# A change to a kernel

A Trainium2 kernel in Tile. Each change is traced through the code before it is run; then its result is given, and at the end why.

## The inputs

From the reference program:

~~~python
D_MODEL = 1024
BATCH = 1
SEQ = 512
DEPTH = 1
HEAD_DIM = 64
MOBA_HEADS = D_MODEL // 128
MOBA_WIDTH = MOBA_HEADS * HEAD_DIM
DIFF_HEADS = D_MODEL // 256
DIFF_QK_WIDTH = DIFF_HEADS * 2 * HEAD_DIM
DIFF_VDIM = 2 * HEAD_DIM
DIFF_WIDTH = DIFF_HEADS * DIFF_VDIM
MIX_WIDTH = MOBA_WIDTH + DIFF_WIDTH
IN_WIDTH = 4 * MOBA_WIDTH + 2 * DIFF_QK_WIDTH + 2 * DIFF_WIDTH
MOBA_BLOCK = 256
MOBA_TOPK = 3
MOBA_QCHUNK = 32
DIFF_QBLOCK = 128
NORM_EPS = 1e-6
NEG_INF = -1e30
D_MIX = D_MODEL
ATTN_HEADS = (D_MIX // 2) // HEAD_DIM
ATTN_DIM = ATTN_HEADS * HEAD_DIM
CONV_DIM = D_MIX - ATTN_DIM
CONV_K = 3
IDX_HEADS = 8
IDX_DIM = 64
IDX_SCALE = (IDX_DIM ** -0.5) * (IDX_HEADS ** -0.5)
TOPK_KEYS_MAX = 256
QUERY_BLOCK = 128
ROPE_THETA = 500000.0
ROPE_DIM = HEAD_DIM // 4
N_EXPERTS = 64
TOP_K_EXPERTS = 8
EXPERT_DIM = 256
SHARED_DIM = 256
ROUTED_SCALE = 2.5
DISPATCH_BLOCK = 128
EPS = 1e-6
IN_COLS = sum(IN_SPLITS)
_drawn_inputs = setup_inputs
def setup_inputs(seed=0):
    out = dict(first_inputs(seed))
    for name, value in second_inputs(seed + 1).items():
        if name != "x":
            out[name + "_2"] = value
    return out
def setup_inputs(seed=0):
    import zlib
    import numpy as np
    out = dict(_drawn_inputs(seed))
    spreads = {}
    factors = {'moba_q_norm': 5.265,
     'moba_k_norm': 5.834,
     'diff_q_norm': 3.587,
     'diff_k_norm': 3.969,
     'lambda_q2': 4.835,
     'lambda_k2': 6.013,
     'diff_subln': 3.134,
     'norm1_g_2': 2.971,
     'q_norm_g_2': 37.983,
     'k_norm_g_2': 42.063,
     'kidx_norm_g_2': 30.119,
     'lambda_q1': 4.805,
     'lambda_k1': 6.612,
     'norm2_g_2': 8.0,
     'router_bias_2': 8.0}
    for name, (base, spread) in spreads.items():
        noise = np.random.default_rng([zlib.crc32(name.encode()), seed]).standard_normal(out[name].shape)
        drawn = base * np.exp(spread * noise) if base else spread * noise
        out[name] = __import__('jax').numpy.asarray(drawn.astype(out[name].dtype))
    for name, factor in factors.items():
        out[name] = (out[name] * factor).astype(out[name].dtype)
    return out
~~~

## The kernel

This version passes the check below. Parts that the changes do not touch are left out, as marked.

~~~python
import math
from contextlib import ExitStack
import numpy as np
import concourse.bass as bass
import concourse.tile as tile
from concourse import mybir
F32 = mybir.dt.float32
F32R = mybir.dt.float32r
I32 = mybir.dt.int32
BF16 = mybir.dt.bfloat16
ET = mybir.EngineType
AF = mybir.ActivationFunctionType
# ... lines 13 to 22 left out
class K:
    def __init__(self, ctx, tc, A, out, taps=None):
# ... lines 25 to 27 left out
        self.RA, self.RB, self.TL, self.only2 = 3, 2, 4, False
        self.R = self.RA + self.RB
# ... lines 30 to 32 left out
    def rsqrt(self, y, a, n, name="rs"):
        V = self.nc.vector
        sh = self.small.tile([128, n], I32, name=name + "_i")
        t = self.small.tile([128, n], F32, name=name + "_t")
        V.tensor_scalar(sh, a.bitcast(I32), 1, None, op0=OP.logical_shift_right)
        V.tensor_scalar(y.bitcast(I32), sh, -1.0, float(0x5F3759DF), op0=OP.mult, op1=OP.add)
# ... lines 39 to 56 left out
    def proj_nat(self, xh, xl, pieces, ncol=512, acc=None, quarters=range(4), first=None):
        nc = self.nc
        acc = acc or [self.ps.tile([128, 512], F32, name="acc", bufs=4) for _ in range(NT)]
        for q in quarters:
            hi, lo = first if first and q == 0 else self.wsplit(pieces, ncol, q)
            self.pump(self.rate)
            for t in range(NT):
                ts = slice(t * 128, (t + 1) * 128)
# ... lines 65 to 70 left out
    def proj_T(self, xh, xl, pieces, ncol=512):
        nc = self.nc
        ne = -(-ncol // 128)
        acc = [self.ps.tile([128, 512], F32, name="acc", bufs=4) for _ in range(ne)]
        for q in range(4):
            hi, lo = self.wsplit(pieces, ncol, q)
            self.pump(self.rate)
            for e in range(ne):
                m = min(128, ncol - e * 128)
                es = slice(e * 128, e * 128 + m)
# ... lines 81 to 94 left out
    def scale_rows(self, dst, src, r):
        nc = self.nc
        for cs in (slice(0, 512), slice(512, D)):
# ... lines 98 to 118 left out
    def qk_norm(self, acc, parts, name, rope=None, row=None):
# ... lines 120 to 167 left out
    def stack(self, qn, nq, nk, first=0):
        nc, big = self.nc, self.big
        qs, ks, kl = [], [], []
        for j in range((nq + nk) // 2):
# ... lines 172 to 183 left out
            else:
                k = big.tile([128, 2, 512], F32R, name="kT", bufs=2)
                l = big.tile([64, 2, 512], F32R, name="kX", bufs=2)
                for h in range(2):
                    at, other = slice(h * 64, (h + 1) * 64), slice((1 - h) * 64, (2 - h) * 64)
# ... lines 189 to 194 left out
    def softmax_rows(self, i, qT, kT, kX, bias, P):
# ... lines 196 to 198 left out
        qs = slice(i * 128, (i + 1) * 128)
# ... lines 200 to 240 left out
    def consts(self):
        nc, ctx, tc, A = self.nc, self.ctx, self.tc, self.A
        c = self.c = ctx.enter_context(tc.tile_pool(name="consts", bufs=1))
        self.ps1 = ExitStack()
        self.ps = self.ps1.enter_context(tc.tile_pool(name="ps", bufs=1, space=PSUM, reuse_waits="tile"))
# ... lines 246 to 269 left out
    def block1(self):
# ... lines 271 to 282 left out
        for cs in (slice(0, 512), slice(512, D)):
# ... lines 284 to 291 left out
        self.bg, self.rate = [], 1
        moT = self.b1b.tile([128, 4, 512], F32, name="moT", bufs=1)
        don = self.b1b.tile([128, NT, 4, 128], F32, name="don", bufs=1)
        def tables():
# ... lines 296 to 318 left out
            self.bg = [self.ada_gen(j) for j in range(6)]
# ... lines 320 to 330 left out
        def moba_unit(u, V, acc=None):
            acc = acc or self.proj_nat(hh, hl, pq(0, u))
            qn = self.qk_norm(acc, [(slice(0, 4), gm, True), (slice(4, 8), None, True)], "m", row=(self.rx, self.rx2))
# ... lines 334 to 341 left out
        def diff_unit(u, V):
            acc = self.proj_nat(hh, hl, pq(4 * H, u))
            qn = self.qk_norm(acc, [(slice(0, 4), gd, True), (slice(4, 8), None, True)], "d", row=(self.rx, self.rx2))
# ... lines 345 to 368 left out
        acc = None
        with self.tc.manual_schedule(engines={ET.Activation}):
# ... lines 371 to 389 left out
        acc = self.proj_T(hh, hl, [(w, 7 * H, 512)])
# ... lines 391 to 394 left out
        acc = self.proj_T(hh, hl, [(w, 3 * H, 512)])
# ... lines 396 to 413 left out
    def block1_out(self):
# ... lines 415 to 429 left out
        for cb in range(2):
            acc = self.proj_nat(mh, ml, [(A["w_out"][0], cb * 512, 512)])
            for t in range(NT):
                v = self.x1[:, t, cb * 512:(cb + 1) * 512]
# ... lines 434 to 443 left out
    def ada_gen(self, j):
        nc, A = self.nc, self.A
        w = A["w_ada_2"][0]
        for hb in range(2):
# ... lines 448 to 451 left out
            for k in range(0, NK, 2):
# ... lines 453 to 457 left out
                yield
# ... lines 459 to 466 left out
        yield
    def pump(self, n=1):
        for _ in range(n):
            while self.bg:
                try:
                    next(self.bg[0])
                    break
                except StopIteration:
                    self.bg.pop(0)
# ... lines 476 to 501 left out
    def block2_in(self):
        nc, A = self.nc, self.A
        n1 = self.cols(A["norm1_g_2"][0], "n1")
        while len(self.ada) < 3:
            self.pump()
# ... lines 507 to 518 left out
    def block2(self):
# ... lines 520 to 528 left out
        acc = self.proj_T(hh, hl, [(w, KI, 72)], 72)
# ... lines 530 to 558 left out
        acc = self.proj_nat(hh, hl, [(w, QI, 512)])
        qn = self.qk_norm(acc, [(slice(0, 8), None, False)], "i", rope=True)
# ... lines 561 to 583 left out
        def topk():
# ... lines 585 to 588 left out
            yield
            for rd in range(16):
                for i in (1, 2, 3):
# ... lines 592 to 594 left out
                    yield
# ... lines 596 to 598 left out
            yield
        self.bg.insert(0, topk())
# ... lines 601 to 605 left out
        def unit_qk(u):
            acc = self.proj_nat(hh, hl, pq(u))
            qn = self.qk_norm(acc, [(slice(0, 4), gq, True), (slice(4, 8), gk, True)], "a", rope=True)
# ... lines 609 to 613 left out
        acc = self.proj_nat(hh, hl, [(w, V0, 512)])
# ... lines 615 to 631 left out
        while self.bg and len(self.ada) < 6:
            self.pump()
# ... lines 634 to 636 left out
        acc = self.proj_T(hh, hl, [(w, BG, 512)])
# ... lines 638 to 645 left out
        acc = self.proj_nat(mh, ml, [(A["w_out_2"][0], 0, 512)], quarters=range(2))
# ... lines 647 to 649 left out
    def block2_out(self):
        nc, A = self.nc, self.A
        mh, ml, acc = self.mix
        x2 = self.x2
        g1 = self.big.tile([128, D], F32, name="gate1")
        for cb in range(2):
            piece = [(A["w_out_2"][0], cb * 512, 512)]
            acc = self.proj_nat(mh, ml, piece) if cb else self.proj_nat(mh, ml, piece, acc=acc, quarters=range(2, 4))
            cs = slice(cb * 512, (cb + 1) * 512)
            if cb == 0:
# ... lines 660 to 664 left out
            for t in range(NT):
# ... lines 666 to 669 left out
                nc.scalar.activation(sq, x2[:, t, cs], AF.Square, accum_out=self.ssq[:, cb, t:t + 1])
# ... lines 671 to 763 left out
    def bank(self, name, i=0):
        return self.fixed(self.ps2, name, i, {"p1": 2, "y": 4}.get(name, 1), [128, 512])
    def xg(self, e):
        return self.fixed(self.px, "xg", e, self.LA + 1, [128, 16, 128])
    def w13(self, e):
        return self.fixed(self.rp if e % self.R < self.RA else self.rpb[e % self.R], "w13_", e, self.R, [128, 2, NK, 256])
    def w2t(self, e):
        return self.fixed(self.rp if e % self.R < self.RA else self.rpb[e % self.R] if e % self.R == self.RA else self.rpd, "w2t_", e, self.R, [128, 2, D])
    def load_static(self):
        nc, A = self.nc, self.A
        for e in range(self.RA):
            for j, name in enumerate(("w1_2", "w3_2")):
                nc.sync.dma_start(self.w13(e)[:, j], A[name][0, e].rearrange("(p k) f -> p k f", k=NK))
                yield
            nc.sync.dma_start(self.w2t(e), A["w2_2"][0, e].rearrange("(k p) d -> p k d", p=128))
            yield
# ... lines 780 to 788 left out
    def load_place(self, e, part):
        nc = self.nc
        c = nc.values_load(self.clsi[0:1, e:e + 1], engines=(ET.SP,), min_val=0, max_val=len(self.ARMS) - 1,
                           skip_runtime_bounds_check_because="a sum of comparisons")
        with self.tc.If(c > 0):
            ev = nc.values_load(self.ordi[0:1, e:e + 1], engines=(ET.SP,), min_val=0, max_val=63,
# ... lines 795 to 799 left out
    def pace(self, ap):
        if len(self.loads) >= self.THR:
            self.nc.values_load(self.loads[-self.THR].bitcast(I32), engines=(ET.SP,),
# ... lines 803 to 806 left out
    def h2_rows(self, big, keep):
# ... lines 808 to 810 left out
        wrh, wrl = self.wr
        ss = self.small.tile([128, NT], F32, name="ss")
        r = self.small.tile([128, NT], F32, name="r")
        nc.vector.tensor_tensor(ss, self.ssq[:, 0], self.ssq[:, 1], op=OP.add)
        nc.vector.tensor_scalar(ss, ss, 1.0 / D, EPS, op0=OP.mult, op1=OP.add)
        self.rsqrt(r, ss, NT)
        dg = big.tile([128, NT, 128], F32, name="dg")
        for t in range(NT):
            nc.vector.tensor_scalar(dg[:, t], self.ident, r[:, t:t + 1], None, op0=OP.mult)
        hh = keep.tile([128, NK, 512], F32R, name="hh2")
        hl = keep.tile([128, NK, 512], F32R, name="hl2")
        pl = self.bank("lp")
        banks = [("p1", 0), ("p1", 1), ("pt", 0), ("y", 0), ("y", 1), ("y", 2), ("y", 3)]
        for k in range(NK + 2):
            if k in self.XR:
                t, eng = self.XR[k]
                xn = big.tile([128, D], F32, name="xn", bufs=3)
                if eng:
                    nc.scalar.activation(xn, x2[:, t], AF.Copy, scale=r[:, t:t + 1])
                else:
                    nc.gpsimd.tensor_scalar(xn, x2[:, t], r[:, t:t + 1], None, op0=OP.mult)
                nc.sync.dma_start(self.h2d[t * 128:(t + 1) * 128], xn)
            if k < NK:
                p = self.bank(*banks[k % len(banks)])
                for t in range(NT):
                    nc.tensor.matmul(p[:, t * 128:(t + 1) * 128], x2[:, t].rearrange("p (i b) -> p b i", b=NK)[:, k],
                                     dg[:, t], start=True, stop=True)
                f = big.tile([128, 512], F32, name="hTf", bufs=2)
                n2k, s2k = self.n2c[:, k:k + 1], self.s2c[:, k:k + 1]
                nc.scalar.activation(hh[:, k], p, AF.Identity, scale=n2k, bias=s2k)
                if k in self.FD:
                    nc.vector.tensor_scalar(f, p, n2k, s2k, op0=OP.mult, op1=OP.add)
                else:
                    nc.scalar.activation(f, p, AF.Identity, scale=n2k, bias=s2k)
                nc.vector.tensor_tensor(hl[:, k], f, hh.bitcast(F32)[:, k], op=OP.subtract)
            if k >= 2:
                j = k - 2
                nc.tensor.matmul(pl[:64], wrh[:, j], hh[:, j], start=(j == 0), stop=False)
                nc.tensor.matmul(pl[:64], wrl[:, j], hh[:, j], start=False, stop=False)
                nc.tensor.matmul(pl[:64], wrh[:, j], hl[:, j], start=False, stop=(j == 7))
        lt = self.keep.tile([64, 512], F32, name="lt")
        nc.scalar.activation(lt, pl[:64], AF.Sigmoid)
        self.hT = hh, hl
        return lt
    def route(self, big, lt):
        nc, V = self.nc, self.nc.vector
        self.lab("router")
# ... lines 858 to 864 stand in the diff
        V.tensor_tensor(bs, p[:, :, :64], self.rb[:, None, :].to_broadcast([128, NT, 64]), op=OP.add)
        mr = big.tile([128, NT, 64], F32, name="rmr")
        mk = big.tile([128, NT, 64], BF16, name="rmk")
        m8 = big.tile([128, NT, 8], F32, name="rm8")
        for t in range(NT):
            V.max(m8[:, t], bs[:, t])
            V.match_replace(mr[:, t], m8[:, t], bs[:, t], -3e38)
        V.tensor_tensor(mk, mr, bs, op=OP.not_equal)
        RA = self.RA
        p3 = self.bank("p1", 1).rearrange("p (t e) -> p t e", t=NT)
        self.positions(p3[:, :, :RA], mk[:, :, :RA])
        self.lab("counts")
        pc = self.bank("p1", 0)
        for t in range(NT):
            nc.tensor.matmul(pc[:, :64], self.onesb, mk[:, t], start=(t == 0), stop=(t == NT - 1))
        for t in range(NT):
            nc.tensor.matmul(pc[:64, 64:65], mk[:, t], self.onesb[:, 0:1], start=(t == 0), stop=(t == NT - 1))
        pm = self.bank("pt")
        for t in range(NT):
# ... lines 884 to 902 stand in the diff
        pg = self.bank("pt")
        for t in range(NT):
# ... lines 905 to 914 stand in the diff
        nc, V, RA = self.nc, self.nc.vector, self.RA
        ccol = cnt[:64, 64:65]
        key = big.tile([64, 64], F32, name="key")
        V.scalar_tensor_tensor(key, cnt[:64, :64], 64.0, self.iota64[:64], op0=OP.mult, op1=OP.subtract)
        kc = big.tile([64, 1], F32, name="kc")
        V.scalar_tensor_tensor(kc, ccol, 64.0, self.tcol[:64], op0=OP.mult, op1=OP.subtract)
        gtm = big.tile([64, 64], F32, name="gtm")
        gtn = big.tile([64, 64], F32, name="gtn")
        r_, n_, m_, ih, ia, u_, pl_ = [big.tile([64, 1], F32, name=f"w{i}") for i in range(7)]
        V.tensor_scalar(gtm, key, kc, None, op0=OP.is_gt)
        V.tensor_scalar(gtn, cnt[:64, :64], 0.0, None, op0=OP.is_gt)
        V.tensor_reduce(r_, gtm[:, RA:], AX.X, OP.add)
        V.tensor_reduce(n_, gtn[:, RA:], AX.X, OP.add)
        V.tensor_scalar(m_, n_, float(self.TL), 0.0, op0=OP.subtract, op1=OP.max)
        V.scalar_tensor_tensor(ih, r_, 2.0, m_, op0=OP.mult, op1=OP.is_lt)
        V.tensor_tensor(ia, r_, m_, op=OP.is_lt)
        V.scalar_tensor_tensor(u_, r_, -1.5, m_, op0=OP.mult, op1=OP.add)
        V.tensor_tensor(ia, ia, ih, op=OP.subtract)
        V.tensor_scalar(u_, u_, 2.0, -1.0, op0=OP.mult, op1=OP.add)
        V.tensor_tensor(ih, ih, r_, op=OP.mult)
        V.tensor_tensor(u_, u_, ia, op=OP.mult)
        V.scalar_tensor_tensor(u_, r_, float(RA), u_, op0=OP.add, op1=OP.add)
        V.tensor_tensor(pl_, u_, ih, op=OP.add)
        V.tensor_copy(pl_[:RA], self.tcol[:RA])
        oh = big.tile([64, 64], F32, name="oh64")
# ... lines 940 to 955 stand in the diff
        V.tensor_copy(self.ordi, pc[0:1, 192:256])
        cs_ = big.tile([1, 64], F32, name="cslot")
        V.tensor_copy(cs_, pc[0:1, 256:320])
        V.tensor_copy(self.cnti, cs_)
        self.classes(big, self.clsi[:, RA:], cs_[:, RA:])
        mn = big.tile([1, 2], F32, name="cmax")
        V.tensor_reduce(mn[:, 0:1], cs_, AX.X, OP.max)
        V.tensor_scalar(mn[:, 1:2], n_[0:1], float(RA), None, op0=OP.add)
        V.tensor_copy(self.maxn, mn)
        V.scalar_tensor_tensor(self.posm[:, :, RA:], pp[:, :, RA:64], 1.0, mkP[:, :, RA:], op0=OP.add, op1=OP.mult)
        return oh
    def gates(self, big, gT, oh):
        nc, RA = self.nc, self.RA
        self.lab("gates")
        pq = self.bank("pt").rearrange("p (t e) -> p t e", t=NT)
        for t in range(NT):
            nc.tensor.matmul(pq[:, t, :64], gT[:, t * 128:(t + 1) * 128], oh, start=True, stop=True)
        self.gate_parts(big, pq[:, :, RA:64], slice(RA, 64))
    def positions(self, out, mk):
        for t in range(NT):
            for u in range(t + 1):
                self.nc.tensor.matmul(out[:, t], self.trib if u == t else self.onesb, mk[:, u], start=(u == 0),
                                      stop=(u == t))
    def gate_parts(self, big, g, es):
        V = self.nc.vector
        n = es.stop - es.start
        for i in range(3):
            V.tensor_copy(self.rh[:, :, es, 2 + i], g)
            if i < 2:
                f = big.tile([128, NT, 64], F32, name="gsp", bufs=2)[:, :, :n]
                V.tensor_tensor(f, g, self.rh[:, :, es, 2 + i], op=OP.subtract)
                g = f
    def classes(self, big, out, cnt):
        V = self.nc.vector
        n = cnt.shape[1]
        more = big.tile([1, 64, len(self.ARMS) - 1], F32, name="more", bufs=1)[:, :n]
        cls = big.tile([1, 64], F32, name="cls", bufs=1)[:, :n]
        V.tensor_tensor(more, cnt[:, :, None].to_broadcast(list(more.shape)),
                        self.upto[:, None, :].to_broadcast(list(more.shape)), op=OP.is_gt)
        V.tensor_reduce(cls, more, AX.X, OP.add)
        V.tensor_copy(out, cls)
    def lists_a(self, cols, ws):
        for w, c in zip(ws, cols):
            o = self.fixed(self.pa, "oh", w, self.OH, [128, NT, 256], BF16)
            for t in range(NT):
                self.nc.vector.tensor_scalar(o[:, t], self.iota256, c[:, t:t + 1], None, op0=OP.is_equal)
    def lists_b(self, ws, rh):
        nc, V = self.nc, self.nc.vector
        L = self.bank("lp")[:, 0:40].rearrange("p (w b v) -> p w b v", w=4, b=2)
        for w in ws:
            o = self.fixed(self.pa, "oh", w, self.OH, None)
# ... lines 1007 to 1010 left out
    def lists_c(self, ws, tab):
        nc, V = self.nc, self.nc.vector
        W = ws.stop - ws.start
        L = self.bank("lp")[:, 0:40].rearrange("p (w b v) -> p w b v", w=4, b=2)[:, ws]
        sb = lambda name, n: self.fixed(self.pa, name, 0, 1, [128, 4, 2] + n)[:, ws]
# ... lines 1016 to 1029 left out
        V.tensor_copy(tab[128, 1], g)
    def lists_d(self, ws, tab):
        nc, V = self.nc, self.nc.vector
        W = ws.stop - ws.start
        r32, r64 = (self.fixed(self.pa, n, 0, 1, None)[:, ws] for n in ("l_r32", "l_r64"))
        P = self.bank("pt")
        p32 = P[:, 64:64 + 12 * W].rearrange("p (w b v) -> p w b v", w=W, b=2)
        p64 = P[:, 128:128 + 4 * W].rearrange("p (w b v) -> p w b v", w=W, b=2)
        nc.tensor.matmul(p32, self.sel[32], r32, start=True, stop=True)
        nc.tensor.matmul(p64, self.sel[64], r64, start=True, stop=True)
        V.tensor_scalar(tab[32, 0], p32[:, :, :, :4], 4.0, self.sub4, op0=OP.mult, op1=OP.add)
        V.tensor_copy(tab[32, 1], p32[:, :, :, 4:6])
        V.tensor_scalar(tab[64, 0], p64[:, :, :, 0], 2.0, self.sub2, op0=OP.mult, op1=OP.add)
        V.tensor_copy(tab[64, 1], p64[:, :, :, 1])
    def lists(self, c, what, ws=slice(0, 4)):
        tab = {k: v[:, 4 * c + ws.start:4 * c + ws.stop] for k, v in self.tab.items()}
        self.lab(f"lists{c}")
        for w in range(ws.start, ws.stop):
            if "a" in what:
                self.lists_a([self.posm[:, :, 4 * c + w]], [w])
            if "b" in what:
                self.lists_b([w], lambda w, t: self.rh[:, t, 4 * c + w])
        if "c" in what:
            self.lists_c(ws, tab)
        if "d" in what:
            self.lists_d(ws, tab)
    def split(self, loads, eng, times=None):
        nc, big = self.nc, self.keep
        raw = big.tile([128, 256], F32, name="wsr", bufs=6)
        hi = big.tile([128, 256], F32R, name="wsh", bufs=6)
        lo = big.tile([128, 256], F32R, name="wsl", bufs=6)
        for c0, n, ap in loads:
            nc.sync.dma_start(raw[:, c0:c0 + n], ap)
        if times is not None:
            eng.tensor_tensor(raw, raw, times, op=OP.mult)
        nc.scalar.activation(hi, raw, AF.Copy)
        eng.tensor_tensor(lo, raw, hi.bitcast(F32), op=OP.subtract)
        return hi, lo
    def shared_split(self, i):
        A = self.A
        if i < 16:
            h, k = divmod(i, NK)
            loads = [(j * 128, 128, A[n][0].rearrange("(p k) f -> p k f", k=NK)[:, k, h * 128:(h + 1) * 128])
                     for j, n in enumerate(("ws1_2", "ws3_2"))]
            times = None
        else:
            c, k = divmod(i - 16, 2)
            cs = slice(c * 256, (c + 1) * 256)
# ... lines 1078 to 1091 stand in the diff
                a = acc[2 * h + j]
# ... lines 1093 to 1127 stand in the diff
        for s in range(sum(arm) // 32):
            self.nc.gpsimd.indirect_dma_start(
                out=st["xg"][:, s], out_offset=None, in_=h2v,
                in_offset=bass.IndirectOffsetOnAxis(ap=st["tab"][32, 0][:, s // 4, s % 4:s % 4 + 1], axis=0),
                bounds_check=4 * T - 1, oob_is_err=False)
    def turn(self, st, arm):
        for s in range(sum(arm) // 32):
            self.nc.vector.transpose(st["xT"][:, :, s * 32:(s + 1) * 32],
                                     st["xg"][:, s].rearrange("p (j k) -> p k j", j=32))
    def scale(self, st, arm):
        for k in range(NK if arm else 0):
            x = st["xT"][:, k, :sum(arm)]
            self.nc.scalar.activation(x, x, AF.Identity, scale=self.n2c[:, k:k + 1], bias=self.s2c[:, k:k + 1])
    def first(self, st, arm):
        nc, xT, w13 = self.nc, st["xT"], st["w13"]
        p = [self.bank("p1", j) for j in range(2)]
        if not arm:
            return
        if arm[0] < 128:
            S = arm[0] // 32
            for s in range(S):
                for k in range(NK):
                    for q in range(4):
                        nc.tensor.matmul(p[0][q * 32:(q + 1) * 32, s * 128:(s + 1) * 128], xT[:, k, s * 32:(s + 1) * 32],
                                         w13[:, :, k].rearrange("p j (c q i) -> p q j c i", c=2, q=4)[:, q],
                                         start=(k == 0), stop=(k == NK - 1))
            pv = p[0][:, :S * 128].rearrange("p (s j f) -> p j s f", s=S, j=2)
            h = st["h"][:, :S * 64]
            hv = h.rearrange("p (s f) -> p s f", s=S)
            nc.scalar.activation(hv, pv[:, 0], AF.Silu)
            nc.vector.tensor_tensor(hv, pv[:, 1], hv, op=OP.mult)
            for s in range(S):
                nc.vector.transpose(st["hT"][:, :, s * 32:(s + 1) * 32],
                                    h[:, s * 64:(s + 1) * 64].rearrange("p (c i) -> p c i", c=2))
            return
        n = sum(arm)
        for j in range(2):
            for f in range(2):
                for k in range(NK):
                    nc.tensor.matmul(p[j][:, f * n:(f + 1) * n], w13[:, j, k, f * 128:(f + 1) * 128], xT[:, k, :n],
                                     start=(k == 0), stop=(k == NK - 1))
            pv = p[j][:, :2 * n].rearrange("p (f n) -> p f n", f=2)
            h = st["hT"][:, :, :n]
            if j == 0:
                nc.scalar.activation(h, pv, AF.Silu)
            else:
                nc.vector.tensor_tensor(h, pv, h, op=OP.mult)
    def second(self, st, arm):
        nc, tc, hT, w2t = self.nc, self.tc, st["hT"], st["w2t"]
        prev, bank = [], 0
        for b, v in enumerate(arm):
# ... lines 1179 to 1187 left out
            for o in range(0, w, 512):
                y = self.bank("y", bank)
                bank += 1
# ... lines 1191 to 1194 left out
                nc.vector.scalar_tensor_tensor(ys[:, o:o + ww], y[:, :ww], gate,
                                               self.g2[v][:, o:o + ww], op0=OP.mult, op1=OP.mult)
            if prev:
                nc.gpsimd.memset(self.fixed(self.pa, "spacer", 0, 1, [1, 1]), 0.0)
            s = nc.gpsimd.indirect_dma_start(
                out=self.accd.rearrange("t (a f) -> (t a) f", a=m),
                out_offset=bass.IndirectOffsetOnAxis(ap=ix, axis=0),
                in_=ys[:, :w], in_offset=None, compute_op=OP.add,
                bounds_check=m * T - 1, oob_is_err=False)
            for o in prev:
                tc.declare_no_dep(s.ins, o.ins, reason="an expert has a token once")
            prev.append(s)
    def rows(self, e):
        return self.xg(e).rearrange("p (s a) b -> p s (a b)", s=8)
    def tiles(self, e):
        fixed, pa, pb = self.fixed, self.pa, self.pbs[e % 2]
        return {"w13": self.w13(e), "w2t": self.w2t(e),
                "xT": fixed(pb, "xT", e, 2, [128, NK, 256]),
                "h": fixed(pb, "h", e, 2, [128, 128]),
                "hT": fixed(pa, "hT", e, 2, [128, 2, 256]),
                "ys": lambda: [fixed(self.pd, "ys", 2 * e + b, self.YS, [128, D]) for b in range(2)] + [fixed(self.pd, "yt", 0, 1, [128, 256])]}
    def arms(self, e, engines):
        for i in self.tc.Switch({g: self.st[e]["c"] for g in engines}, len(self.ARMS)):
            yield self.ARMS[i]
    def make(self, i):
        self.lab(f"make{i}")
        st = self.st[i] = {"tab": {k: v[:, i] for k, v in self.tab.items()}, "xg": self.rows(i)}
        st["c"] = self.nc.values_load(self.clsi[0:1, i:i + 1], min_val=0, max_val=len(self.ARMS) - 1,
                                      engines=(ET.PE, ET.Activation, ET.DVE, ET.Pool),
                                      skip_runtime_bounds_check_because="a sum of comparisons")
        for arm in self.arms(i, (ET.Pool,)):
            self.gather(st, arm)
    def turned(self, e):
        self.lab(f"turn{e}")
        self.st[e].update(self.tiles(e))
        for arm in self.arms(e, (ET.DVE,)):
            self.turn(self.st[e], arm)
    def scaled(self, e):
        for arm in self.arms(e, (ET.Activation,)):
            self.scale(self.st[e], arm)
    def firsts(self, e):
        self.lab(f"first{e}")
        for arm in self.arms(e, (ET.PE, ET.Activation, ET.DVE)):
            self.first(self.st[e], arm)
    def experts(self):
        nc, tc = self.nc, self.tc
        lab, LA = self.lab, self.LA
        st, arms = self.st, self.arms
# ... lines 1243 to 1248 stand in the diff
                if LA < i < 64:
                    self.make(i)
                e = i - LA
                if 0 < e < 64:
                    self.turned(e)
                    self.scaled(e)
                e = i - LA - 1
                if 0 <= e < 64:
                    if e:
                        self.firsts(e)
                    if e + self.R < 64:
                        lab(f'load{e + self.R}')
                        self.load_place(e + self.R, 0)
                e = i - LA - 2
                if 0 <= e < 64:
                    lab(f'second{e}')
                    for arm in arms(e, (ET.PE, ET.DVE, ET.Pool)):
                        self.second(st[e], arm)
                    if e + self.R < 64:
                        lab(f'load{e + self.R}')
                        self.load_place(e + self.R, 1)
                c, r = divmod(i - LA, 4)
                if c + 2 < 16 and r > 0:
                    self.lists(c + 2, "b", slice(r - 1, r))
                if c + 1 < 16:
                    if r == 0:
                        self.lists(c + 1, "b", slice(3, 4))
                        self.lists(c + 1, "c")
                    elif r == 1:
                        self.lists(c + 1, "d")
                if c + 2 < 16:
                    self.lists(c + 2, "a", slice(r, r + 1))
        cmax = nc.values_load(self.maxn[0:1, 0:1], min_val=0, max_val=T,
                              skip_runtime_bounds_check_because="counts of 512 tokens")
        with tc.If(cmax > 256):
            turn = self.pd.tile([128, 1], F32, name="o_turn")
            nc.vector.memset(turn, -1.0)
            with tc.For_i(0, 64, 1) as ev:
                nc.vector.tensor_scalar(turn, turn, 1.0, None, op0=OP.add)
                self.overflow(ev, turn)
    def overflow(self, ev, turn):
        nc, tc, big, V = self.nc, self.tc, self.pd, self.nc.vector
        c = nc.values_load(self.cnti[0:1, bass.ds(ev, 1)], min_val=0, max_val=T,
                           skip_runtime_bounds_check_because="counts of 512 tokens")
        with tc.If(c > 256):
            x = nc.values_load(self.ordi[0:1, bass.ds(ev, 1)], min_val=0, max_val=63, engines=(ET.SP,),
                               skip_runtime_bounds_check_because="an index of 64 experts")
            self.load13(x, self.w13(0))
            self.load2(x, self.w2t(0))
            at = self.fixed(big, "o_at", 0, 1, [128, 64])
            V.tensor_scalar(at, self.iota64, turn, None, op0=OP.is_equal)
            pr = self.fixed(self.pd, "ys", 0, self.YS, None)[:, :NT * 64].rearrange("p (t e) -> p t e", t=NT)
            pos = self.fixed(big, "o_pos", 0, 1, [128, NT])
            rf = self.fixed(big, "o_rf", 0, 1, [128, NT, 5])
            rb = self.fixed(big, "o_rb", 0, 1, [128, NT, 5], BF16)
            atb = at[:, None, :].to_broadcast([128, NT, 64])
            V.tensor_tensor(pr, self.posm, atb, op=OP.mult)
            V.tensor_reduce(pos, pr, AX.X, OP.add)
            V.tensor_scalar(pos, pos, -256.0, None, op0=OP.add)
            for i in range(5):
                V.tensor_tensor(pr, self.rh[:, :, :, i], atb, op=OP.mult)
                V.tensor_reduce(rf[:, :, i], pr, AX.X, OP.add)
            V.tensor_copy(rb, rf)
            tab = {(32, 0): self.fixed(big, "o_ix32", 0, 1, [128, 1, 2, 4], I32),
                   (32, 1): self.fixed(big, "o_gt32", 0, 1, [128, 1, 2, 2])}
            for v in (64, 128):
                tab[v, 0] = self.fixed(big, f"o_ix{v}", 0, 1, [128, 1, 2], I32)
                tab[v, 1] = self.fixed(big, f"o_gt{v}", 0, 1, [128, 1, 2])
            self.lists_a([pos], [0])
            self.lists_b([0], lambda w, t: rb[:, t])
            self.lists_c(slice(0, 1), tab)
            self.lists_d(slice(0, 1), tab)
            st = {"tab": {k: v[:, 0] for k, v in tab.items()}, "xg": self.rows(0), **self.tiles(0)}
            arm = (128, 128)
            self.gather(st, arm)
            self.turn(st, arm)
            self.scale(st, arm)
            self.first(st, arm)
            self.second(st, arm)
    def phase2(self, pool):
        ctx, tc, nc = self.ctx, self.tc, self.nc
        self.OH, self.YS, self.THR, self.loads = 2, 4, 2, []
        RA = self.RA
        LAB.clear()
        self.st = {}
        self.ps1.close()
        self.ps2 = ctx.enter_context(tc.tile_pool(name="ps2", bufs=1, space=PSUM, reuse_waits="tile"))
# ... lines 1336 to 1347 stand in the diff
                    lt = self.h2_rows(big, keep)
# ... lines 1349 to 1393 stand in the diff
        self.x1d = nc.dram_tensor("x1_scratch", (T, D), F32, kind="Internal").ap().rearrange("(t p) d -> p t d", p=128)
        self.adad = nc.dram_tensor("ada_scratch", (1, 6 * D), F32, kind="Internal").ap()
        self.consts()
        self.moe_setup()
        self.bg, self.rate = [], 0
        right = lambda name: pool(name, side="right")
        if self.only2:
            self.ada = {j: self.A["ada"][0, j * D:(j + 1) * D] for j in range(6)}
            self.mt = ctx.enter_context(right("mt"))
            self.rp = ctx.enter_context(right("ring"))
            self.xr = ExitStack()
            self.x2 = self.xr.enter_context(right("x2")).tile([128, NT, D], F32, name="x2")
            self.moe_tables()
            for _ in self.load_static():
                pass
            nc.sync.dma_start(self.x2, self.A["x2"])
            nc.sync.dma_start(self.accd.rearrange("(t p) d -> p t d", p=128), self.x2)
            self.rt = self.xr.enter_context(right("rt"))
            with pool("tmp") as tp:
                self.moe_rows(self.rt)
                for cb in range(2):
                    for t in range(NT):
                        sq = tp.tile([128, 512], F32, name="sq", bufs=2)
                        nc.scalar.activation(sq, self.x2[:, t, cb * 512:(cb + 1) * 512], AF.Square,
                                             accum_out=self.ssq[:, cb, t:t + 1])
            self.phase2(pool)
            return
        with ExitStack() as p1:
            self.pc = p1.enter_context(pool("pc"))
            self.small = p1.enter_context(tc.tile_pool(name="small", bufs=2, reuse_waits="tile"))
            self.consts1()
            self.wp = p1.enter_context(pool("wp"))
            self.hp = p1.enter_context(pool("hp"))
            ada = p1.enter_context(ExitStack())
            self.ap = ada.enter_context(pool("ada"))
            with pool("b1b") as self.b1b:
                with pool("b1") as self.big:
                    self.block1()
                xr = ExitStack()
                self.x1 = xr.enter_context(right("x1")).tile([128, NT, D], F32, name="x1")
                with pool("b1o") as self.big:
                    self.block1_out()
            with pool("b2i") as self.big:
                self.block2_in()
            xr.close()
            with pool("b2") as self.big:
                self.block2()
            self.mt = ctx.enter_context(right("mt"))
            self.rp = ctx.enter_context(right("ring"))
            self.xr = ExitStack()
            self.x2 = self.xr.enter_context(right("x2")).tile([128, NT, D], F32, name="x2")
            ada.close()
            self.rt = self.xr.enter_context(right("rt"))
            with pool("b2o") as self.big:
                self.moe_tables()
                self.bg, self.rate = [self.load_static()], 1
                with tc.manual_schedule(engines={ET.SP}):
                    self.block2_out()
                    while self.bg:
                        self.pump()
        self.phase2(pool)
def model_kernel(tc, A, out, taps=None, only2=False):
    with ExitStack() as ctx:
# ... lines 1457 to 1477 left out
~~~

## The check

Each version is built for the chip and then run in the instruction-level simulator with its race detector on. The run must end, and the outputs must be finite and agree with the reference within bounds. A version can fail by a data race, a semaphore race, a deadlock, NaN or inf, wrong values, a read of memory that it has not written, or a refusal by the build. The simulator fills memory that was never written with NaN and refuses most reads of bytes that still belong to an earlier tile. Tile gives a tile its slot at its first write; tiles of one tag take their slots in the order in which the code first writes them, while other ready work may be reordered; a deadlock over slots is found when the kernel is built. The race detector takes semaphore waits and drains, with what follows from them, as order. Queue order serves between TensorE's matmuls and transposes, except in the row-tile case below; on another engine it does not order a compute instruction's write after an earlier compute instruction's read, whatever the distance. It also counts as data races, when nothing orders them, two engines on one PSUM bank and 32-partition quadrant, reads included; two matmuls from different row tiles of one tiling mode into one bank and quadrant; and two Pool instructions in which different Q7 cores both read or both write the same 16 partitions, the cores being counted from each operand's start partition. A wait on an engine's compute instruction covers its earlier compute instructions. Most reads of SBUF or PSUM bytes last written under another tensor's name are refused, padding included.

## Change 1, to the kernel above

~~~diff
--- before.py
+++ after.py
@@ -858,7 +858,6 @@
         p = self.bank("pt").rearrange("p (t e) -> p t e", t=NT)
         for t in range(NT):
             nc.tensor.transpose(p[:, t, :64], lt[:, t * 128:(t + 1) * 128], self.ident[:64, :64])
-        self.pump(self.PU[0])
         sc = big.tile([128, NT, 64], F32, name="rsc")
         nc.scalar.activation(sc, p[:, :, :64], AF.Copy)
         bs = big.tile([128, NT, 64], F32, name="rbs")
@@ -884,19 +883,16 @@
             nc.tensor.matmul(pm[:64, t * 128:(t + 1) * 128], mk[:, t], self.identb, start=True, stop=True)
         mkT = big.tile([64, 512], BF16, name="mkT")
         nc.scalar.activation(mkT, pm[:64], AF.Copy)
-        self.pump(self.PU[1])
         gt = big.tile([128, NT, 64], F32, name="rgt")
         gs = big.tile([128, NT], F32, name="rgs")
         V.tensor_tensor(gt, mk, sc, op=OP.mult)
         V.tensor_reduce(gs, gt, AX.X, OP.add)
         V.scalar_tensor_tensor(self.posm[:, :, :RA], p3[:, :, :RA], 1.0, mk[:, :, :RA], op0=OP.add, op1=OP.mult)
-        self.lists(0, "a", slice(0, 2))
+        self.lists(0, "ab", slice(0, RA))
         V.reciprocal(gs, gs)
         V.tensor_scalar(gs, gs, 2.5, None, op0=OP.mult)
         V.tensor_tensor(gt, gt, gs[:, :, None].to_broadcast([128, NT, 64]), op=OP.mult)
         self.gate_parts(big, gt[:, :, :RA], slice(0, RA))
-        self.lists(0, "b", slice(0, 2))
-        self.lists(0, "a", slice(2, RA))
         cnt = big.tile([128, 65], F32, name="cnt")
         V.tensor_copy(cnt, pc[:, :65])
         self.classes(big, self.clsi[:, :RA], cnt[0:1, :RA])
@@ -905,10 +901,7 @@
             nc.tensor.transpose(pg[:64, t * 128:(t + 1) * 128], gt[:, t], self.ident)
         gT = big.tile([64, 512], F32, name="gT")
         nc.scalar.activation(gT, pg[:64], AF.Copy)
-        self.pump(self.PU[2])
-        self.lists(0, "b", slice(2, RA))
         self.lists(0, "c", slice(0, RA))
-        self.pump(self.PU[3])
         self.lists(0, "d", slice(0, RA))
         return mkT, cnt, gT, pc
     def places(self, big, mkT, cnt, pc):
@@ -940,16 +933,13 @@
         V.tensor_scalar(oh, self.iota64[:64], pl_, None, op0=OP.is_equal)
         ohb = big.tile([64, 64], BF16, name="ohb")
         V.tensor_copy(ohb, oh)
-        self.pump(self.PU[4])
         pk = self.bank("p1", 1).rearrange("p (t e) -> p t e", t=NT)
         for t in range(NT):
             nc.tensor.matmul(pk[:, t, :64], mkT[:, t * 128:(t + 1) * 128], ohb, start=True, stop=True)
         nc.tensor.matmul(pc[0:1, 192:256], self.tcol[:64], oh, start=True, stop=True)
         nc.tensor.matmul(pc[0:1, 256:320], ccol, oh, start=True, stop=True)
-        self.pump(self.PU[5])
         mkP = big.tile([128, NT, 64], BF16, name="mkP")
         nc.scalar.activation(mkP, pk[:, :, :64], AF.Copy)
-        self.pump(self.PU[6])
         pp = self.bank("p1", 1).rearrange("p (t e) -> p t e", t=NT)
         self.positions(pp[:, :, RA:64], mkP[:, :, RA:])
         self.lab("order")
@@ -1078,14 +1068,16 @@
             loads, times = [(0, 256, A["ws2_2"][0][k * 128:(k + 1) * 128, cs])], self.g2[128][:, cs]
         if i < 24:
             self.ws[i] = self.split(loads, self.nc.gpsimd if i in self.SP else self.nc.vector, times)
-    def shared(self):
+    def shared_first(self):
         self.lab("shared")
         nc, w = self.nc, self.ws
         hh, hl = self.hT
-        sh, sl = [self.keep.tile([128, 2, 512], F32R, name=n) for n in ("sh", "sl")]
+        sh, sl = self.sT = [self.keep.tile([128, 2, 512], F32R, name=n) for n in ("sh", "sl")]
         acc = [self.bank("y", i) for i in range(4)]
         for i in range(16):
             h, k = divmod(i, NK)
+            if i not in w:
+                self.shared_split(i)
             hi, lo = w[i]
             for j in range(2):
                 js = slice(j * 128, (j + 1) * 128)
@@ -1093,35 +1085,36 @@
                 nc.tensor.matmul(a, hi[:, js], hh[:, k], start=(k == 0), stop=False)
                 nc.tensor.matmul(a, hi[:, js], hl[:, k], start=False, stop=False)
                 nc.tensor.matmul(a, lo[:, js], hh[:, k], start=False, stop=(k == 7))
-                if j == 0:
-                    self.shared_split(i + self.SA)
-                yield
             if k == 7:
                 sg = self.fixed(self.pa, "hT", h, 2, [128, 2, 256]).rearrange("p a b -> p (a b)")
                 nc.scalar.activation(sg, acc[2 * h], AF.Silu)
                 nc.vector.tensor_tensor(sg, acc[2 * h + 1], sg, op=OP.mult)
                 nc.scalar.activation(sh[:, h], sg, AF.Copy)
                 nc.vector.tensor_tensor(sl[:, h], sg, sh.bitcast(F32)[:, h], op=OP.subtract)
+    def shared_second(self):
+        nc, w = self.nc, self.ws
+        sh, sl = self.sT
+        for i in range(16, 22):
+            if i not in w:
+                self.shared_split(i)
         for cb in range(2):
             for k in range(2):
+                if (cb, k) in ((0, 1), (1, 0)):
+                    self.shared_split(22 + cb)
                 for t in range(NT):
                     ts = slice(t * 128, (t + 1) * 128)
-                    y = acc[t]
+                    y = self.bank("y", t)
                     for c in range(2):
                         hi, lo = w[16 + 4 * cb + 2 * c + k]
                         yc = y[:, c * 256:(c + 1) * 256]
                         nc.tensor.matmul(yc, sh[:, k, ts], hi, start=(k == 0 and c == 0), stop=False)
                         nc.tensor.matmul(yc, sh[:, k, ts], lo, start=False, stop=False)
                         nc.tensor.matmul(yc, sl[:, k, ts], hi, start=False, stop=(k == 1 and c == 1))
-                    if t == 0:
-                        for i in ((20, 21), (22,), (23,), ())[2 * cb + k]:
-                            self.shared_split(i)
                     if k == 1:
                         ys = self.fixed(self.pa, "hT", t, 2, None).rearrange("p a b -> p (a b)")
                         cs = slice(cb * 512, (cb + 1) * 512)
                         nc.scalar.activation(ys, y, AF.Copy)
                         nc.gpsimd.dma_start(self.accd[ts, cs], ys, accum_op=OP.add)
-                    yield
     ARMS = [(), (32,), (64,), (128,), (128, 32), (128, 64), (128, 64, 32), (128, 128)]
     def gather(self, st, arm):
         h2v = self.h2d.rearrange("t (a f) -> (t a) f", a=4)
@@ -1243,6 +1236,7 @@
         nact = nc.values_load(self.maxn[0:1, 1:2], min_val=0, max_val=64,
                               skip_runtime_bounds_check_because="a count of 64 experts")
         with ExitStack() as nest:
+            nest.enter_context(tc.manual_schedule())
             for i in range(LA, 64 + LA + 2):
                 if i >= 12 and i % 4 == 0:
                     nest.enter_context(tc.If(nact > i - LA - 2))
@@ -1336,12 +1330,10 @@
         right = lambda name: ctx.enter_context(pool(name, side="right"))
         kept = ExitStack()
         self.keep = kept.enter_context(pool("p2k"))
-        order = ExitStack()
-        order.enter_context(tc.manual_schedule())
         with pool("p2r") as low:
             with pool("p2t") as keep:
                 with pool("p2h") as big, tc.tile_pool(name="small2", bufs=1, reuse_waits="tile") as self.small:
-                    self.ws, self.SP, self.FD, self.SA = {}, range(16), (1, 3, 5, 7), 5
+                    self.ws, self.SP, self.FD, self.SA = {}, range(5), (1, 3, 5, 7), 5
                     self.XR = {0: (0, 0), 1: (1, 0), 3: (2, 1), 5: (3, 1)}
                     for i in range(self.SA):
                         self.shared_split(i)
@@ -1349,45 +1341,32 @@
                 self.xr.close()
                 self.px, self.pa = right("px"), right("pa")
                 self.pbs = [right("pb0")]
-                nc.gpsimd.memset(self.xg(0), 0.0)
-                self.bg, self.PU, pu = [self.shared()], [3, 3, 3, 3, 3, 3, 3], self.pump
+                for e in range(3):
+                    nc.gpsimd.memset(self.xg(e), 0.0)
                 mkT, cnt, gT, pc = self.route(low, lt)
-                self.make(0)
-                nc.gpsimd.memset(self.xg(1), 0.0)
                 oh = self.places(low, mkT, cnt, pc)
-                self.make(1)
-                nc.gpsimd.memset(self.xg(2), 0.0)
-                self.make(2)
-                pu(3)
-                self.gates(low, gT, oh)
-                self.turned(0)
-                pu(6)
-                self.scaled(0)
-                self.lists(0, "a", slice(RA, 4))
-                pu(6)
-                self.lists(0, "b", slice(RA, 4))
-                self.lists(0, "c", slice(RA, 4))
-                self.lists(1, "a", slice(0, 1))
-                while self.bg:
-                    pu()
+                self.shared_first()
+                for e in range(3):
+                    self.make(e)
             self.rpb = {RA: right("ringb")}
             self.load_place(RA, 0)
             self.load_place(RA, 1)
             self.pbs.append(right("pb1"))
+            self.shared_second()
+            self.gates(low, gT, oh)
+            self.lists(0, "abcd", slice(RA, 4))
+            self.lists(1, "ab", slice(0, 3))
+            self.lists(1, "a", slice(3, 4))
+        self.turned(0)
+        self.scaled(0)
         kept.close()
         self.rpb[RA + 1] = right("ringc")
         self.rpd = right("ringd")
         self.load_place(RA + 1, 0)
         self.load_place(RA + 1, 1)
         self.firsts(0)
-        self.lists(0, "d", slice(RA, 4))
-        self.lists(1, "a", slice(1, 2))
-        self.lists(1, "b", slice(0, 2))
-        self.lists(1, "a", slice(2, 4))
-        self.lists(1, "b", slice(2, 3))
         self.pd = right("pd")
         self.experts()
-        order.close()
     def build(self):
         ctx, tc, nc = self.ctx, self.tc, self.nc
         pool = lambda name, **k: tc.tile_pool(name=name, bufs=1, reuse_waits="tile", **k)
~~~

### Trace

1. Hunks in order.
 - `route`: the pumps go. `self.lists(0, "ab", slice(0, RA))` replaces three split "a" and "b" calls and now stands above `V.reciprocal` and `gate_parts`. It touches `posm`, `oh` (2 slots), `rh` and bank `lp`.
 - `places`: three pumps go. Banks `p1` 0 and 1 are unchanged.
 - `shared` becomes `shared_first` (splits 0..15, `y` banks, `sh`/`sl` kept as `self.sT`) and `shared_second` (splits 16..23, `y` banks, `hT`, accumulate DMA into `accd`).
 - `experts`: `tc.manual_schedule()` now covers only the expert loop.
 - `phase2`: the whole-phase manual schedule goes, `SP` becomes `range(5)`, three memsets of `xg` come first, and the order of `make`, `gates`, `lists`, `turned` and `scaled` changes.

2. `route`, head. `sc` is copied from `pt` by ScalarE after four transposes. Removing a pump removes no producer of `p`, `sc` or `bs`. The waits are generated from tile accesses, so nothing goes with the pump except the shared work, which is called elsewhere.

3. `route`, lists call. RA = 3. The new call runs w = 0, 1, 2, each "a" then "b". With `OH` = 2, w=0 takes slot 0, w=1 slot 1, and w=2 slot 0 again. Is slot 0 overwritten before its read? Part "b" of w=0 precedes "a" of w=2 in code order, so the one-hot is consumed first. Slot order is sound.

4. What does "a" need? `self.posm[:, :, c*4 + w]` for w 0..2. `V.scalar_tensor_tensor(self.posm[:, :, :RA], ...)` is the line just above. It is satisfied.

5. What does "b" need? The second operand is `lambda w, t: self.rh[:, t, 4 * c + w]`, the whole last axis of `rh`. Its length is 5: `L` is 40 columns viewed as w=4, b=2, v=5, and `overflow` reads `self.rh[:, :, :, i]` `for i in range(5)`. Who writes columns 2, 3 and 4 for experts 0..2? The printed writer is `gate_parts`: `V.tensor_copy(self.rh[:, :, es, 2 + i], g)` for i = 0, 1, 2. In `route` its call is `self.gate_parts(big, gt[:, :, :RA], slice(0, RA))`.

6. Position of that call. Before the change: "a", reciprocal, scale by 2.5, multiply, `gate_parts`, then "b". After: "ab", reciprocal, scale, multiply, `gate_parts`. So for w=0, t=0 the matmul takes `rh[:, 0, 0, 0:5]` with columns 2..4 not yet written. The same holds for w=1, w=2 and every t. The dependency tracker follows code order: it makes `gate_parts` a write after this read and cannot move it ahead. Absence of a manual schedule therefore does not help; the read precedes the write on every schedule.

7. Could something earlier have filled those columns? `moe_tables` and `moe_rows` are left out, so a memset of `rh` cannot be excluded. In the printed passing code none is needed, since experts 3..63 get their gates from `gates()` before their "b". If the columns are unwritten, the bytes are either NaN filler or still belong to a phase 1 tile. `rh` is used up to `overflow`, so it outlives `rt`, which suggests the pool `mt`. `mt` is opened on the right after `xr.close()` freed the 16 KiB `x1` there. Such a read is refused. If a zero fill existed, experts 0..2 would get gate 0 and the output would be finite but wrong.

8. Does the result matter downstream? "c" runs after `gate_parts`, but it reads `L` in bank `lp`, whose matmuls already ran. The gates of experts 0..2 come from there through `tab`, and `second` multiplies by `gate`. The lambda reads are not repeated.

9. `shared_first`. `ws` holds 0..4 at entry. For i=5, `if i not in w` calls `self.shared_split(5)`, which takes slot 6 of 6. i=6 needs the slot of split 0, whose last readers are the i=0 matmuls already emitted. i=15 needs split 9's slot, also consumed. No slot cycle. `hh`, `hl` live in `p2t`, and the call is inside that `with`.

10. `shared_second`. Splits 16..21 fill six slots. At (0,0) the reads are w[16] and w[18]. At (0,1) `shared_split(22)` takes the slot of 16, already read; the reads are 17 and 19. At (1,0) `shared_split(23)` takes a slot already read; the reads are 20 and 22. At (1,1) they are 21 and 23. All indices exist. The `y` groups use `start` only at k=0, c=0, so column halves share one clear. `PSUM` reuse of `y` between cb=0 and cb=1 goes through the ScalarE copy on the same tile, so the order is tracked.

11. `self.keep` is `p2k`, closed after `shared_second`, so `sh` and `sl` are live there. `low` (`p2r`) still holds `gT` and `oh` when `gates(low, gT, oh)` runs. `lists(0, "abcd", slice(RA, 4))` follows `gates`, so expert 3's columns of `rh` are written first, in contrast to step 6.

12. `lists(1, "ab", slice(0, 3))` then "a" for w=3: w=3 uses slot 1, after w=1's "b". The loop at i=LA starts with `lists(1, "b", slice(3, 4))`. For c=2, "a" of w=0 takes slot 0. This is consistent. `make(1)` and `make(2)` follow the three memsets and find tables from "d" of `route`.

13. The finding is step 6. It is met in `route`, before any expert runs. The leading outcome is a read of unwritten or stale bytes of `rh`; NaN in the gates is the alternative label if the filler is merely propagated, and wrong values if an unseen fill exists. The other moves traced hold up. The forecast is a refusal of the `rh` read in the first "b" matmul.

Verdict before the run: it reads memory that it has not written, or goes out of bounds (chance of passing: 3 in 100).

### Result

The version read memory that it had not written, or went out of bounds.

~~~text
RuntimeError: Attempt to read data for sbuf tensor rh_6137 (id: 1180) accessed memory that's potentially conflicting with
  - P_5835 (line 225, 
~~~

## Trying a fix

Step 6 found it: `rh_6137` is the table that part "b" reads before `gate_parts` fills it. `P_5835` names the other tensor, as in step 7's stale-bytes case; the message is cut after line 225. The merged call must follow `gate_parts`. Later printed calls already follow theirs.

~~~diff
--- before.py
+++ after.py
@@ -889,9 +889,9 @@
         V.tensor_reduce(gs, gt, AX.X, OP.add)
         V.scalar_tensor_tensor(self.posm[:, :, :RA], p3[:, :, :RA], 1.0, mk[:, :, :RA], op0=OP.add, op1=OP.mult)
-        self.lists(0, "ab", slice(0, RA))
         V.reciprocal(gs, gs)
         V.tensor_scalar(gs, gs, 2.5, None, op0=OP.mult)
         V.tensor_tensor(gt, gt, gs[:, :, None].to_broadcast([128, NT, 64]), op=OP.mult)
         self.gate_parts(big, gt[:, :, :RA], slice(0, RA))
+        self.lists(0, "ab", slice(0, RA))
         cnt = big.tile([128, 65], F32, name="cnt")
         V.tensor_copy(cnt, pc[:, :65])
~~~

With the call below `gate_parts`, columns 2 to 4 of `rh` for experts 0 to 2 are written before the first "b" matmul, and the tracked dependency orders the two. The two `oh` slots still alternate "a" and "b", and no tile or byte is added. What remains is a second fault hidden behind this refusal, such as one from dropping the manual schedule around the shared expert; a pass is likelier than not. Chance of passing: 77 in 100.

The patched version passed the check.

The pass confirms the order of `gate_parts` and part "b" as the fault, and shows no second one behind it; the patched version was not run on a chip. The patch cures the fault and keeps the merged call. It gives up the earlier place of "a" for experts 0 and 1, which needs only `posm` of what `route` computes. No other printed place needs mending.

## Why change 1 failed

The check refuses most reads of bytes that still belong to an earlier tile, as its own text says. Before the change, only "a" stood above `gate_parts` for experts 0 and 1, and both parts of expert 2 stood below it, so every "b" found its gates written. By the code, a chip would take leftover bytes as the gates of three experts and give wrong output; not run.

The trace in hindsight. The forecast of the trace was right, and steps 5 and 6 decided it. The result settles step 7's doubt about an unseen fill: the bytes still counted as an earlier tile's, so NaN filler or zero gates were not what came first.

Step 7's placing of `rh` in the pool `mt` over the freed `x1` was a guess, as the allocation is left out; the message names `P_5835`, not `x1`. Step 8 leans on the left-out bodies of `lists_b` and `second`. Steps 5 and 6, and the try after them, also take the matmul that reads `rh` from the left-out lines of `lists_b`; the message and the pass bear that read out. Step 1 miscounts: the new call replaces four split calls in `route`, "a" and "b" for `slice(0, 2)` and for `slice(2, RA)`, not three; nothing later rests on it.

To carry over. When calls are merged or moved earlier, list every slice of each operand that the moved call reads, here all five entries of `rh`, and check that each has its writer above the new position.
